# SSD scan: PSUM bank assignment of the second gate projection and the B transposes, with the matching PE waits

A Trainium2 kernel in raw Bass, reviewed for correctness before it was run.

## The reference

~~~python
import math
import jax, jax.numpy as jnp
from jax import lax
import numpy as np
D_MODEL = 1024
BATCH = 1
SEQ = 512
DEPTH = 2
N_MIXERS = 2
N_SSD_LAYERS = (DEPTH + 1) // 2
N_ATTN_LAYERS = DEPTH // 2
SSD_EXPAND = 2
SSD_D_INNER = SSD_EXPAND * D_MODEL
SSD_HEADDIM = 64
SSD_HEADS = SSD_D_INNER // SSD_HEADDIM
SSD_D_STATE = 128
SSD_GROUPS = 8
SSD_HPG = SSD_HEADS // SSD_GROUPS
SSD_CONV = 5
SSD_CHUNK = 128
SSD_GN = SSD_GROUPS * SSD_D_STATE
SSD_CONV_DIM = SSD_D_INNER + 2 * SSD_GN
SSD_IN_DIM = SSD_D_INNER + SSD_CONV_DIM + 2 * SSD_HEADS
ATTN_HEADS = 8
ATTN_HEAD_DIM = 64
ATTN_V_HEAD = 2 * ATTN_HEAD_DIM
ATTN_QK_DIM = ATTN_HEADS * 2 * ATTN_HEAD_DIM
ATTN_V_DIM = ATTN_HEADS * ATTN_V_HEAD
ATTN_IN_DIM = 2 * ATTN_QK_DIM + 2 * ATTN_V_DIM
Q_BLOCK = 128
REL_BUCKETS = 32
REL_MAX_DIST = 128
RMS_EPS = 1e-6
kernel_name = "bidir_hybrid_ssd_diffattn_trunk"
def rmsnorm(x, w):
    x32 = x.astype(jnp.float32)
    y = x32 * lax.rsqrt(jnp.mean(x32 * x32, axis=-1, keepdims=True) + RMS_EPS)
    return (y * w.astype(jnp.float32)).astype(x.dtype)
def t5_bucket(rel):
    nb = REL_BUCKETS // 2
    max_exact = nb // 2
    ret = (rel > 0).astype(jnp.int32) * nb
    n = jnp.abs(rel)
    nf = jnp.maximum(n, 1).astype(jnp.float32)
    large = max_exact + (jnp.log(nf / max_exact) / math.log(REL_MAX_DIST / max_exact)
                         * (nb - max_exact)).astype(jnp.int32)
    large = jnp.minimum(large, nb - 1)
    return ret + jnp.where(n < max_exact, n, large)
def ssd_chunked(xin, a, bm, cm):
    b, l, g, r, p = xin.shape
    c = l // SSD_CHUNK
    q = SSD_CHUNK
    X = xin.reshape(b, c, q, g, r, p)
    B = bm.reshape(b, c, q, g, SSD_D_STATE)
    C = cm.reshape(b, c, q, g, SSD_D_STATE)
    A = jnp.transpose(a.reshape(b, c, q, g, r), (0, 3, 4, 1, 2))
    a_cs = jnp.cumsum(A, axis=-1)
    seg = a_cs[..., :, None] - a_cs[..., None, :]
    mask = jnp.tril(jnp.ones((q, q), dtype=bool))
    L = jnp.where(mask, jnp.exp(jnp.minimum(seg, 0.0)), 0.0)
    y_diag = jnp.einsum('bclgn,bcsgn,bgrcls,bcsgrp->bclgrp', C, B, L, X)
    decay_states = jnp.exp(a_cs[..., -1:] - a_cs)
    states = jnp.einsum('bcsgn,bgrcs,bcsgrp->bcgrpn', B, decay_states, X)
    chunk_decay = jnp.exp(a_cs[..., -1])
    def step(carry, inp):
        s_c, d_c = inp
        new = carry * d_c[..., None, None] + s_c
        return new, carry
    init = jnp.zeros_like(states[:, 0])
    _, prev = lax.scan(step, init, (jnp.moveaxis(states, 1, 0), jnp.moveaxis(chunk_decay, -1, 0)))
    prev = jnp.moveaxis(prev, 0, 1)
    y_off = jnp.einsum('bclgn,bcgrpn,bgrcl->bclgrp', C, prev, jnp.exp(a_cs))
    return (y_diag + y_off).reshape(b, l, g, r, p).astype(xin.dtype)
def ssd_mixer(h, w_in, conv_w, conv_b, dt_bias, a_log, d_skip, norm_w, w_out):
    b, l, _ = h.shape
    proj = h @ w_in
    z, xbc, dt = jnp.split(proj, [SSD_D_INNER, SSD_D_INNER + SSD_CONV_DIM], axis=-1)
    half = SSD_CONV // 2
    xbc = lax.conv_general_dilated(xbc, conv_w[:, None, :], (1,), [(half, half)],
                                   dimension_numbers=('NWC', 'WIO', 'NWC'),
                                   feature_group_count=SSD_CONV_DIM)
    xbc = jax.nn.silu(xbc + conv_b)
    xs, bm, cm = jnp.split(xbc, [SSD_D_INNER, SSD_D_INNER + SSD_GN], axis=-1)
    xs = xs.reshape(b, l, SSD_GROUPS, SSD_HPG, SSD_HEADDIM)
    bm = bm.reshape(b, l, SSD_GROUPS, SSD_D_STATE)
    cm = cm.reshape(b, l, SSD_GROUPS, SSD_D_STATE)
    dt = jax.nn.softplus((dt.reshape(b, l, 2, SSD_HEADS) + dt_bias).astype(jnp.float32))
    a = -jnp.exp(a_log.astype(jnp.float32))
    def direction(d_idx, flip):
        dtg = dt[:, :, d_idx].reshape(b, l, SSD_GROUPS, SSD_HPG)
        xin = xs * dtg[..., None].astype(xs.dtype)
        aa = dtg * a[d_idx].reshape(SSD_GROUPS, SSD_HPG)
        B_, C_ = bm, cm
        if flip:
            xin, aa, B_, C_ = (jnp.flip(t, axis=1) for t in (xin, aa, B_, C_))
        y = ssd_chunked(xin, aa, B_, C_)
        return jnp.flip(y, axis=1) if flip else y
    y = direction(0, False) + direction(1, True) \
        + xs * d_skip.reshape(SSD_GROUPS, SSD_HPG)[:, :, None]
    y = y.reshape(b, l, SSD_D_INNER)
    y = rmsnorm(y * jax.nn.silu(z), norm_w)
    return y @ w_out
def diff_attn_mixer(h, w_in, q_norm, k_norm, lam_vec, subln, w_out, rel_bias, layer_idx):
    b, l, _ = h.shape
    proj = h @ w_in
    q, k, v, z = jnp.split(proj, [ATTN_QK_DIM, 2 * ATTN_QK_DIM, 2 * ATTN_QK_DIM + ATTN_V_DIM], axis=-1)
    q = rmsnorm(q.reshape(b, l, ATTN_HEADS, 2, ATTN_HEAD_DIM), q_norm) * (ATTN_HEAD_DIM ** -0.5)
    k = rmsnorm(k.reshape(b, l, ATTN_HEADS, 2, ATTN_HEAD_DIM), k_norm)
    v = v.reshape(b, l, ATTN_HEADS, ATTN_V_HEAD)
    lam_init = 0.8 - 0.6 * math.exp(-0.3 * layer_idx)
    lv = lam_vec.astype(jnp.float32)
    lam = jnp.exp(jnp.sum(lv[0] * lv[1])) - jnp.exp(jnp.sum(lv[2] * lv[3])) + lam_init
    nb = l // Q_BLOCK
    qblocks = jnp.moveaxis(q.reshape(b, nb, Q_BLOCK, ATTN_HEADS, 2, ATTN_HEAD_DIM), 1, 0)
    kpos = jnp.arange(l, dtype=jnp.int32)
    def block(args):
        qb, i = args
        qpos = i * Q_BLOCK + jnp.arange(Q_BLOCK, dtype=jnp.int32)
        bias = rel_bias[t5_bucket(kpos[None, :] - qpos[:, None])]
        bias = jnp.transpose(bias, (2, 0, 1)).astype(jnp.float32)
        s = jnp.einsum('bqhtd,bkhtd->bhtqk', qb, k).astype(jnp.float32) + bias[None, :, None]
        pr = jax.nn.softmax(s, axis=-1)
        attn = pr[:, :, 0] - lam * pr[:, :, 1]
        return jnp.einsum('bhqk,bkhe->bqhe', attn.astype(v.dtype), v)
    o = lax.map(block, (qblocks, jnp.arange(nb, dtype=jnp.int32)))
    o = jnp.moveaxis(o, 0, 1).reshape(b, l, ATTN_HEADS, ATTN_V_HEAD)
    o = rmsnorm(o, subln) * (1.0 - lam_init)
    o = o.reshape(b, l, ATTN_V_DIM) * jax.nn.silu(z)
    return o @ w_out
def setup_inputs(seed: int = 0) -> dict:
    key = jax.random.key(seed)
    ks = jax.random.split(key, 20)
    f32 = jnp.float32
    nrm = lambda k, shape, scale: jax.random.normal(k, shape, f32) * scale
    NS, NA = N_SSD_LAYERS, N_ATTN_LAYERS
    x = jax.random.normal(ks[0], (BATCH, SEQ, D_MODEL), f32)
    norm_w = 1.0 + nrm(ks[1], (DEPTH, D_MODEL), 0.1)
    ssd_w_in = nrm(ks[2], (NS, D_MODEL, SSD_IN_DIM), D_MODEL ** -0.5)
    ssd_conv_w = nrm(ks[3], (NS, SSD_CONV, SSD_CONV_DIM), SSD_CONV ** -0.5)
    ssd_conv_b = nrm(ks[4], (NS, SSD_CONV_DIM), 0.02)
    dt0 = jnp.exp(jax.random.uniform(ks[5], (NS, 2, SSD_HEADS), f32)
                  * (math.log(0.1) - math.log(0.001)) + math.log(0.001))
    ssd_dt_bias = dt0 + jnp.log(-jnp.expm1(-dt0))
    ssd_a_log = jnp.log(jax.random.uniform(ks[6], (NS, 2, SSD_HEADS), f32, 1.0, 16.0))
    ssd_d = 1.0 + nrm(ks[7], (NS, SSD_HEADS), 0.1)
    ssd_norm_w = 1.0 + nrm(ks[8], (NS, SSD_D_INNER), 0.1)
    ssd_w_out = nrm(ks[9], (NS, SSD_D_INNER, D_MODEL), SSD_D_INNER ** -0.5)
    attn_w_in = nrm(ks[10], (NA, D_MODEL, ATTN_IN_DIM), D_MODEL ** -0.5)
    attn_q_norm = 1.0 + nrm(ks[11], (NA, ATTN_HEAD_DIM), 0.1)
    attn_k_norm = 1.0 + nrm(ks[12], (NA, ATTN_HEAD_DIM), 0.1)
    attn_lambda = nrm(ks[13], (NA, 4, ATTN_HEAD_DIM), 0.1)
    attn_subln = 1.0 + nrm(ks[14], (NA, ATTN_V_HEAD), 0.1)
    attn_w_out = nrm(ks[15], (NA, ATTN_V_DIM, D_MODEL), ATTN_V_DIM ** -0.5)
    rel_bias = nrm(ks[16], (REL_BUCKETS, ATTN_HEADS), 0.5)
    return {"x": x, "norm_w": norm_w,
            "ssd_w_in": ssd_w_in, "ssd_conv_w": ssd_conv_w, "ssd_conv_b": ssd_conv_b,
            "ssd_dt_bias": ssd_dt_bias, "ssd_a_log": ssd_a_log, "ssd_d": ssd_d,
            "ssd_norm_w": ssd_norm_w, "ssd_w_out": ssd_w_out,
            "attn_w_in": attn_w_in, "attn_q_norm": attn_q_norm, "attn_k_norm": attn_k_norm,
            "attn_lambda": attn_lambda, "attn_subln": attn_subln, "attn_w_out": attn_w_out,
            "rel_bias": rel_bias}
def reference(x, norm_w, ssd_w_in, ssd_conv_w, ssd_conv_b, ssd_dt_bias, ssd_a_log, ssd_d,
              ssd_norm_w, ssd_w_out, attn_w_in, attn_q_norm, attn_k_norm, attn_lambda,
              attn_subln, attn_w_out, rel_bias):
    h = x
    for i in range(DEPTH):
        hn = rmsnorm(h, norm_w[i])
        j = i // N_MIXERS
        if i % N_MIXERS == 0:
            out = ssd_mixer(hn, ssd_w_in[j], ssd_conv_w[j], ssd_conv_b[j], ssd_dt_bias[j],
                            ssd_a_log[j], ssd_d[j], ssd_norm_w[j], ssd_w_out[j])
        else:
            out = diff_attn_mixer(hn, attn_w_in[j], attn_q_norm[j], attn_k_norm[j],
                                  attn_lambda[j], attn_subln[j], attn_w_out[j], rel_bias, i)
        h = h + out.astype(h.dtype)
    return h
_drawn_inputs = setup_inputs
def setup_inputs(seed=0):
    import zlib
    import numpy as np
    out = dict(_drawn_inputs(seed))
    spreads = {}
    factors = {'attn_q_norm': 3.129, 'attn_k_norm': 3.475, 'attn_lambda': 8.0}
    for name, (base, spread) in spreads.items():
        noise = np.random.default_rng([zlib.crc32(name.encode()), seed]).standard_normal(out[name].shape)
        drawn = base * np.exp(spread * noise) if base else spread * noise
        out[name] = __import__('jax').numpy.asarray(drawn.astype(out[name].dtype))
    for name, factor in factors.items():
        out[name] = (out[name] * factor).astype(out[name].dtype)
    return out
~~~

## The kernel before

This version passed the check below.

Parts that the change does not touch are left out, as marked.

~~~python
import math
from contextlib import ExitStack
from typing import NamedTuple
import numpy as np
import concourse.bass as bass
from concourse import mybir
F32 = mybir.dt.float32
F32R = mybir.dt.float32r
ALU = mybir.AluOpType
ACT = mybir.ActivationFunctionType
AXX = mybir.AxisListType.X
ds = bass.ds
P = 128
L = 512
NC = L // P
D = 1024
KT = D // P
EPS = 1e-6
RING = 4
AHEAD = 3
HEADS, HD, N = 32, 64, 128
GROUPS = 8
HPG = HEADS // GROUPS
GW = HPG * HD
DI = HEADS * HD
COL_X, COL_B, COL_C, COL_DT = DI, 2 * DI, 2 * DI + GROUPS * N, 2 * DI + 2 * GROUPS * N
TAPS = 5
CT = (DI + 2 * GROUPS * N) // P
GT = DI // P
SLOTS = 6
UNITS_SSD = GROUPS * SLOTS
UNITS_O1 = 2 * (DI // (2 * P))
AH = 8
SEG = 128
UPH = KT // 2
U_O1 = UNITS_SSD
U_AT = U_O1 + UNITS_O1
U_O2 = U_AT + AH * UPH
U_END = U_O2 + 2 * (AH // 2)
O2_UNITS = ((0, 0), (0, 1), (0, 2), (1, 0), (1, 1), (1, 2), (0, 3), (1, 3))
LAM_INIT = 0.8 - 0.6 * math.exp(-0.3 * 1)
BUCKETS, MAX_DIST = 32, 128
BW = 2 * L - P
# ... lines 44 to 46 left out
PC_END = PC_D + GT
# ... lines 48 to 78 left out
def build(nc, x, norm_w, ssd_w_in, ssd_conv_w, ssd_conv_b, ssd_dt_bias, ssd_a_log, ssd_d,
# ... lines 80 to 82 left out
    with stack:
        def sb(name, shape, dt=F32, where=stack):
            return where.enter_context(nc.sbuf_tensor(name, shape, dt))
        def sem(name):
            return stack.enter_context(nc.semaphore(name))
# ... lines 88 to 92 left out
        par = sb("par", [P, PC_END])
        ident = sb("ident", [P, P])
        upto = sb("upto", [P, P])
        from_ = sb("from_", [P, P])
# ... lines 97 to 103 left out
        x_dec = sb("x_dec", [P, 2, NC - 1, GW], F32, ssd)
        B_nat = sb("B_nat", [P, NC, N], F32, ssd)
        below = sb("below", [P, 2, P], F32, ssd)
        BT = sb("BT", [P, L], F32, ssd)
# ... lines 108 to 153 left out
        bank = [stack.enter_context(nc.psum_tensor(f"bank{i}", [P, L], F32)) for i in range(8)]
        acs_rows = nc.dram_tensor("acs_rows", (2 * HEADS, L), F32).ap()
        exp_rows = nc.dram_tensor("exp_rows", (2, HEADS, L), F32).ap()
        bias_rows = nc.dram_tensor("bias_rows", (AH, 2 * L), F32).ap()
# ... lines 158 to 231 left out
        par_rows = ((stage[:, 0:P], cw[0:P, :]),
                    (stage[0:32, P:2 * P], cw[P:P + 32, :]),
                    (stage[32:64, P:2 * P], ssd_conv_b.rearrange("a (t c) -> (a t) c", c=P)),
                    (stage[64:80, P:2 * P], ssd_norm_w.rearrange("a (t c) -> (a t) c", c=P)),
                    (stage[80:96, P:2 * P], norm_w.rearrange("a (t c) -> (a t) c", c=P)),
                    (stage[96:112, 2 * P:2 * P + 2], ssd_d.rearrange("a (t c) -> (a t) c", c=2)))
        o_chan = o_sq[:, :, :].rearrange("p c n -> p (c n)")
        u_last = o_nat[:, :, :].rearrange("p c n -> p (c n)")
        gate_ch = ztan[:, :, :].rearrange("p c n -> p (c n)")
        dtw_two = w_hi[:, 3, :].rearrange("p (k t n) -> p k t n", k=KT, t=2)
        dtw_raw = w_raw[:, 3, 0:KT * 2 * HEADS].rearrange("p (k n) -> p k n", k=KT)
        ln_part = bank[4][:, 0:NC * 2 * HEADS]
        u_part = bank[5][:, 0:NC * 2 * HEADS]
        a_part = bank[4][:, NC * 2 * HEADS:NC * 2 * HEADS + 2 * HEADS]
        f_rows = bias_fill[:, 0:2 * L]
        relb = bias_fill[:, 2 * L:2 * L + BUCKETS]
        def f32(ap):
            return ap.bitcast(F32)
        def flat(t):
            return t[:, :, :, :].rearrange("p c d n -> p (c d n)")
        def flat3(t):
            return (t if isinstance(t, bass.AP) else t[:, :, :]).rearrange("p c n -> p (c n)")
        def by_block(b):
            return b[:, :].rearrange("p (c n) -> p c n", c=NC)
        def by_dir(t):
            return t[:, :, :, :].rearrange("p c d n -> p c (d n)")
        def pair(k):
            return prev[:, k, :, :].rearrange("p d n -> p (d n)")
        def state_banks(g):
            return (4, 6, 7) if isinstance(g, int) and g == GROUPS - 1 else (4, 2, 3)
        def off_part(g, n):
            if isinstance(g, int) and g == GROUPS - 1:
                return n // 2, n % 2, bank[4 + n % 2]
            return n % 2, n // 2, bank[(2, 4, 3, 5)[n]]
        def off_cols(d):
            return slice(P, L) if d == 0 else slice(0, L - P)
        def conv_bank(m, half, slot):
            if isinstance(m, int) and m < 0 and slot > 3:
                return bank[2] if slot == 4 else bank[7]
            return bank[5] if slot == 0 else bank[ssd_unit(m, half, slot).c % 2]
        def conv_tile(it, slot):
            return (None, None, it * 2, it * 2 + 1, it + GT, it + (GT + GROUPS))[slot]
        oT_hi_flat = oT_hi[:, :, :].rearrange("p t n -> p (t n)")
        oT_lo_flat = oT_lo[:, :, :].rearrange("p t n -> p (t n)")
        def after(eng, s, n):
            if not (isinstance(n, int) and n <= 0):
                eng.wait_ge(s, n)
        def load_rows(queue, g):
            after(queue, diag_done, g * 4)
            if isinstance(g, int) and g == 0:
                queue.wait_ge(rows_out, 16)
            for d in range(2):
                src = acs_rows[ds(g * HPG + d * HEADS, HPG), :]
                queue.dma_start(rows[:, d * HPG:(d + 1) * HPG, :], src.partition_broadcast(P))\
                    .then_inc(rows_in, 16)
        @block.sync
        def _(sp):
            def free_raw(u):
                after(sp, lo_done, u.plus(1 - RING).u)
            def ssd_loads(m, half, slots=range(SLOTS)):
                it = m * 2 + 1 + half
                for slot in slots:
                    col = (it * GW + (slot * P - GW), it * GW + (slot * P - GW), it * GW + COL_X,
                           it * GW + COL_X + P, it * N + COL_B, it * N + COL_C)[slot]
                    u = ssd_unit(m, half, slot)
                    free_raw(u)
                    sp.dma_start(w_raw_k[u.slot], win[:, :, ds(col, P)]).then_inc(raw_in[u.slot], 16)
            for c in range(NC):
                sp.dma_start(xs[:, c, :], x_rows[:, c, :]).then_inc(x_in[c], 16)
            ssd_loads(-1, 1, range(2, 3))
            sp.dma_start(w_raw[:, 3, 0:KT * 2 * HEADS].rearrange("p (k n) -> p k n", k=KT),
                         win[:, :, COL_DT:COL_DT + 2 * HEADS]).then_inc(dtw_in, 16)
            ssd_loads(-1, 1, range(3, 5))
            sp.wait_ge(dtw_lo, 1)
            ssd_loads(-1, 1, range(5, 6))
            ssd_loads(0, 0, range(3))
            sp.wait_ge(rows_sb, 1)
            sp.dma_start(acs_rows, tmp[0:2 * HEADS, :]).then_inc(rows_out, 16)
            sp.wait_ge(erows_sb, 1)
            for d in range(2):
# ... lines 312 to 327 left out
            for n in range(UNITS_O1):
                if n == 8:
                    sp.wait_ge(diag_done, 4 * GROUPS)
                    for c in range(NC):
                        sp.dma_start(h[:, c, :], x_rows[:, c, :]).then_inc(xres_in, 16)
# ... lines 333 to 344 left out
            def head_loads(m, half):
                if not (isinstance(m, int) and m < 0):
                    load_bias(m, half)
                for p in range(UPH):
# ... lines 349 to 373 left out
        def _(pool):
# ... lines 375 to 380 left out
            nc.gpsimd.memset(from_[:, :], 1.0)
            own(nc.gpsimd.memset(ident[:, :], 0.0))
            nc.gpsimd.affine_select(out=ident[:, :], in_=ident[:, :], compare_op=ALU.not_equal, fill=1.0,
                                    base=0, pattern=[[-1, P]], channel_multiplier=1).then_inc(consts, 1)
            nc.gpsimd.affine_select(out=upto[:, :], in_=upto[:, :], compare_op=ALU.is_ge, fill=0.0,
# ... lines 386 to 388 left out
            pool.wait_ge(consts, 1)
            nc.gpsimd.tensor_tensor(fold[:, :], ident[:, 0:2 * HEADS], ident[:, 2 * HEADS:P], ALU.add)
            own(nc.gpsimd.memset(below[:, :, :], 0.0))
            nc.gpsimd.affine_select(out=below[:, 0, :], in_=below[:, 0, :], compare_op=ALU.is_ge, fill=-1.0e30,
# ... lines 393 to 441 left out
            def ssd_iteration(m, half, slots=range(SLOTS), scan=True):
                last_g = isinstance(m, int) and m * 2 + half == GROUPS - 1
                for slot in range(SLOTS):
                    if slot == 0 and last_g:
                        scale_x_dec(GROUPS - 1)
                    if slot in slots:
                        if slot == 0 and last_g:
                            pool.wait_ge(gs_done, 2)
                        split_lo(ssd_unit(m, half, slot).plus(AHEAD))
                    if scan and slot == 0 and not last_g:
                        scale_x_dec(m * 2 + half)
                    if scan and slot > 3 and slot in slots:
                        mask_rows(m * 2 + 1 + half, range(2 * slot - 8, 2 * slot - 6))
                    if scan and slot == 2 and not (isinstance(m, int) and m * 2 + half == 0):
                        squares(m * 2 + half - 1)
            ssd_iteration(-1, 1, range(2, 5), scan=False)
# ... lines 458 to 470 left out
            for n in range(UNITS_O1):
                if n == 6:
                    squares(GROUPS - 1)
                split_lo(fixed(U_O1 + n + AHEAD))
                if n == 1:
# ... lines 476 to 500 left out
            def head_iteration(m, half, it=None):
                def has(back):
                    return it is None or 0 <= it - back < AH
                for s in range(8):
                    if s == 0 and has(1):
# ... lines 506 to 541 left out
        def _(act):
            own = Own(act, own_a)
            def split_hi(u):
                s = u.slot
                act.wait_ge(raw_in[s], u.loaded)
                after(act, unit_done, u.plus(1 - RING).u)
                if isinstance(u.m, int) and u.u == 3:
                    act.wait_ge(dt_mm, 1)
                nc.scalar.copy(w_hi[:, s, :], w_raw[:, s, :]).then_inc(hi_done, 1)
            for dst, src in par_rows[:3]:
                act.dma_start(dst, src).then_inc(par_in, 16)
# ... lines 553 to 565 left out
            act.wait_ge(dtw_in, 16)
            nc.scalar.copy(dtw_two[:, :, 0, :], dtw_raw).then_inc(dtw_hi, 1)
            act.wait_ge(par_done, 1)
            for k in range(KT):
# ... lines 570 to 595 left out
                                     bias=par[:, ds(t + PC_B, 1)],
                                     scale=par[:, ds(t + (PC_W + TAPS // 2 * CT), 1)]).then_inc(evac, 1)
            def tanh(m, half, slot):
                u = ssd_unit(m, half, slot)
                act.wait_ge(conv_done, (m * 2 + 1 + half) * 4 + (slot - 1))
                nc.scalar.activation(conv_bank(m, half, slot)[:, :], c_acc[:, u.c % 2, :], ACT.Tanh).then_inc(tan_done, 1)
            def squares(g):
                for j in range(2):
                    act.wait_ge(g_done, g * 2 + j + 1)
                    after(act, sq_done, g * 2 + j - 1)
                    nc.scalar.activation(sq[:, j, :], gT_flat[:, ds((g * 2 + j) * L, L)], ACT.Square)\
                        .then_inc(sq_in, 1)
            def scan_ops(g, slot, half):
                if slot == 0:
                    after(act, diag_done, g * 4)
                    for i in range(2):
                        act.wait_ge(tr_done, g * 4 + i + 1)
                        nc.scalar.copy(x_nat[:, 2 * i:2 * i + 2, :].rearrange("p c w -> p (c w)"),
                                       bank[2 + i][:, :]).then_inc(x_nat_in, 1)
                last_g = isinstance(g, int) and g == GROUPS - 1
                if slot == 1 and not last_g:
                    copy_b(g)
                if slot == 2:
                    act.wait_ge(st_done, g * 3 + 1)
                    after(act, off_done, g * 4)
                    nc.scalar.copy(pair(0), bank[state_banks(g)[0]][:, :]).then_inc(prev0_in, 1)
                first = isinstance(g, int) and g == 0
                for r in ((0,) if first else (2,), (1, 2, 3) if first else (3,), (), (), (), ())[slot]:
                    exps(g, r)
            def load_decay(g):
                after(act, g_done, g * 2)
                if isinstance(g, int) and g == 0:
                    act.wait_ge(erows_out, 32)
                for i in range(2):
                    act.dma_start(edec[i * HD:(i + 1) * HD, :, :, :].rearrange("p j d l -> p (j d) l"),
                                  exp_rows[i][ds(g * 4, 4), :].partition_broadcast(HD)).then_inc(edec_in, 16)
            def copy_b(g):
                act.wait_ge(tr_done, g * 4 + 3)
                after(act, st_done, g * 3)
                nc.scalar.copy(B_nat[:, :, :].rearrange("p c w -> p (c w)"), bank[4][:, :])\
                    .then_inc(x_nat_in, 1)
            def exps(g, r):
                if isinstance(g, int) and g == 0:
                    act.wait_ge((mask_first, mask_second)[r // 2], r % 2 + 1)
                    act.wait_ge(silu_done, 4)
                else:
                    act.wait_ge(mask_done, (g - 1) * HPG + r + 1)
                if r < 2:
                    after(act, g_done, g * 2 - 1 + r)
                else:
                    act.wait_ge(sum_done, g * HPG + r - 1)
                for d in range(2):
                    for c in range(NC):
                        part = rows[:, d * HPG + r, c * P:(c + 1) * P]
                        dst = bank[6 + r % 2][:, c * P:(c + 1) * P] if d else part
                        ins = nc.scalar.activation(dst, part, ACT.Exp, bias=da[:, c, d, ds(g * HPG + r, 1)])
                ins.then_inc(exp_done, 1)
            def next_hi(k):
                act.wait_ge(hT_done, k + 1)
                nc.scalar.activation(hn_hi[:, k, :], bank[k][:, :], ACT.Copy,
                                     scale=par[:, PC_N1 + k:PC_N1 + k + 1]).then_inc(hT_hi, 1)
            def gated_hi(t):
                if t == 0:
                    act.wait_ge(unit_done, UNITS_SSD)
                act.wait_ge(g_done, t + 1)
                after(act, gs_done, t - KT + 1)
                dst = hn_hi[:, t, :] if t < KT else oT_hi[:, t - KT, :]
                nc.scalar.activation(dst, gT[:, t, :], ACT.Copy,
                                     scale=par[:, PC_NS + t:PC_NS + t + 1]).then_inc(gs_hi, 1)
            def ssd_iteration(m, half, slots=range(SLOTS), scan=True):
                last_g = isinstance(m, int) and m * 2 + half == GROUPS - 1
                for slot in range(SLOTS):
                    if slot == 1 and last_g:
                        gated_hi(0)
                        evacuate(m, half, slot)
                        gated_hi(1)
                        copy_b(GROUPS - 1)
                        split_hi(ssd_unit(m, half, slot).plus(AHEAD))
                        gated_hi(2)
                        gated_hi(3)
                    elif slot in slots:
                        split_hi(ssd_unit(m, half, slot).plus(AHEAD))
                        evacuate(m, half, slot)
                    if scan and slot == 5 and slot in slots:
                        exps(m * 2 + 1 + half, 0)
                    if scan:
                        scan_ops(m * 2 + half, slot, half)
                    if scan and slot == 1 and not (isinstance(m, int) and m * 2 + half == 0):
                        squares(m * 2 + half - 1)
                    if scan and slot == 1:
# ... lines 686 to 701 left out
            act.wait_ge(acs_t, 1)
            nc.scalar.copy(tmp[0:2 * HEADS, :], bank[5][0:2 * HEADS, :]).then_inc(rows_sb, 1)
            nc.scalar.activation(sq[0:2 * HEADS, 0, :], bank[5][0:2 * HEADS, :], ACT.Exp).then_inc(erows_sb, 1)
            tanh(-1, 1, 3)
            act.wait_ge(sp_a, 5)
            for k in range(2):
                nc.scalar.copy(dec2[:, k, 0, :], etot[:, 1 + k, 0, :])
                ins = nc.scalar.copy(dec2[:, k, 1, :], etot[:, 2 - k, 1, :])
            ins.then_inc(dec_in, 1)
            split_hi(ssd_unit(-1, 1, 4).plus(AHEAD))
# ... lines 712 to 721 left out
            for n in range(UNITS_O1):
                if n == 6:
                    squares(GROUPS - 1)
                for t in range(2 * n + 2 if n else GT, min(2 * n + 4, GT)):
                    gated_hi(t)
# ... lines 727 to 750 left out
            def probs_hi(hd, q):
                act.wait_ge(t_done, hd * NC + q + 1)
                if q == 0:
                    after(act, pv_done, hd)
                nc.scalar.copy(aT_hi[:, :, q * P:(q + 1) * P], by_block(bank[6])).then_inc(at_hi, 1)
            def stage_ops(m, half, s, has):
                it = m * 2 + 2 + half
                one, two = (half + 1) % 2, half
                if s == 0 and has(3):
                    act.wait_ge(pv_done, it - 2)
                    after(act, og_done, it - 3)
                    nc.scalar.copy(o_chan[:, :], bank[7][:, :]).then_inc(o_copied, 1)
                if s == 1 and has(2):
                    probs_hi(it - 2, 1)
                    exps(it - 2, 2, two)
                if s == 2:
                    if has(1):
                        act.wait_ge(qkvz_in, it * NC)
                        after(act, pv_done, it - 2)
                        nc.scalar.copy(v_hi[:, one, :, :], qkvz[:, :, 2 * SEG:3 * SEG]).then_inc(v_hi_done, 1)
                        after(act, gate_done, it - 1)
                        nc.scalar.activation(ztan[:, :, :], qkvz[:, :, 3 * SEG:4 * SEG], ACT.Tanh, scale=0.5)\
# ... lines 773 to 779 left out
                if s == 4 and has(1):
                    for j in range(2):
# ... lines 782 to 786 left out
                        else:
                            nc.scalar.copy(qT_hi[:, 1, :], bank[5][:, :]).then_inc(qk_hi, 1)
                if s == 5:
                    if has(3):
# ... lines 791 to 797 left out
                if s == 7:
                    if has(0):
                        if not (isinstance(it, int) and it == 0):
                            act.wait_ge(unit_done, it * UPH + (U_AT + UPH))
                        after(act, tqk_done, it * 2)
                        after(act, v_lo_done, it)
                        after(act, gate_done, it)
                        for c in range(NC):
                            if isinstance(it, int) and it == 0 and c < NC - 1:
                                act.wait_ge(row_mm, c + 1)
                            elif isinstance(it, int) and it == 0:
                                act.wait_ge(unit_done, U_AT + UPH)
                            nc.scalar.activation(qkvz[:, c, :], bank[c][:, :], ACT.Copy,
# ... lines 811 to 814 left out
            def head_iteration(m, half, it=None):
                def has(back):
                    return it is None or 0 <= it - back < AH
                for s in range(8):
                    if s % 2 == 0:
# ... lines 820 to 826 left out
            def o_copy(hd):
                act.wait_ge(pv_done, hd + 1)
                act.wait_ge(og_done, hd)
                nc.scalar.copy(o_chan[:, :], bank[7][:, :]).then_inc(o_copied, 1)
            def o_square(hd):
                act.wait_ge(o_back, hd + 1)
# ... lines 833 to 836 left out
            def partial_sum(c):
                if c < NC - 1:
                    act.wait_ge(part_mm, c + 1)
                else:
                    act.wait_ge(unit_done, U_O2 + 3)
                nc.scalar.copy(partial[c], bank[c][:, :]).then_inc(part_in, 1)
            split_hi(fixed(U_O2 + 3))
            o_copy(AH - 3)
            act.wait_ge(qkvz_in, AH * NC)
            nc.scalar.copy(v_hi[:, 1, :, :], qkvz[:, :, 2 * SEG:3 * SEG]).then_inc(v_hi_done, 1)
            act.wait_ge(gate_done, AH - 1)
            nc.scalar.activation(ztan[:, :, :], qkvz[:, :, 3 * SEG:4 * SEG], ACT.Tanh, scale=0.5).then_inc(ztan_done, 1)
# ... lines 849 to 856 left out
            act.wait_ge(tqk_done, AH * 2)
            nc.scalar.copy(qT_hi[:, 1, :], bank[5][:, :]).then_inc(qk_hi, 1)
            o_hi(AH - 3)
            probs_hi(AH - 2, 3)
# ... lines 861 to 881 left out
            act.wait_ge(u_done, 1)
            nc.scalar.copy(oT_hi[:, AH - 1, :], u_last).then_inc(ot_hi, 1)
            nc.scalar.activation(o_chan[:, :], bank[7][:, :], ACT.Square).then_inc(o_sqd, 1)
            act.wait_ge(k6_mm, NC)
            act.wait_ge(part_done, NC)
            nc.scalar.copy(partial[NC - 1], bank[4 + NC - 1][:, :]).then_inc(part_in, 1)
        @block.vector
        def _(dve):
            own = Own(dve, own_v)
            V = nc.vector
# ... lines 892 to 1095 left out
            OWN_V = 2 * (4 * (TAPS - 2) + 3 + 6)
# ... lines 1097 to 1235 left out
            def head_iteration(m, half, it=None):
                def has(back):
                    return it is None or 0 <= it - back < AH
                for s in range(8):
                    if s == 4 and has(1):
# ... lines 1241 to 1244 left out
            OWN_H = 2 * (4 * (1 + 2) + 2)
# ... lines 1246 to 1333 left out
            for hf in (1, 0):
                for c in range(NC):
                    dve.wait_ge(out_mm, (1 - hf) * NC + c + 1)
                    if hf == 0 and c < NC - 1:
                        dve.wait_ge(k6_in, c + 1)
                    elif hf == 0:
                        dve.wait_ge(part_done, NC + 1)
                    else:
# ... lines 1342 to 1346 left out
        def _(pe):
            T = nc.tensor
# ... lines 1349 to 1357 left out
            for _ in range(20):
                T.transpose(bank[6][:, 0:P], ident[:, :], ident[:, :])
            pe.wait_ge(consts, 2)
            pe.wait_ge(par_in, 48)
            pe.wait_ge(par_in_p, 48)
            pe.wait_ge(par_fix, 1)
            T.transpose(bank[7][:, 0:P], stage[:, 0:P], ident[:, :])
            T.transpose(bank[7][:, P:P + 112], stage[0:112, P:2 * P], ident[0:112, 0:112]).then_inc(par_t, 1)
            def x_columns(c, ks):
                pe.wait_ge(hn_nat, c + 1)
                for k in ks:
                    if c == NC - 1 and k == KT // 2:
                        pe.wait_ge(hn_half, 1)
                    ins = T.transpose(bank[k][:, c * P:(c + 1) * P], xs[:, c, k * P:(k + 1) * P], ident[:, :])
                    if c == NC - 1:
                        ins.then_inc(hn_t, 1)
# ... lines 1374 to 1383 left out
            for k in range(KT):
                pe.wait_ge(hn_done, k + 1)
                if k == 0:
                    x0_high(0)
                    pe.wait_ge(dtw_lo, 1)
                    pe.wait_ge(hn_done, 2)
                for n, b in enumerate((hn_hi, hn_lo)):
                    ins = T.matmul(bank[1][:, :], w_hi[:, 3, k * P:(k + 1) * P], b[:, k, :],
                                   start=k == 0 and n == 0, stop=k == KT - 1 and n == 1)
                if k == KT - 1:
                    ins.then_inc(dt_mm, 1)
                if k:
                    x0_high(k)
            def dt_columns():
                pe.wait_ge(dt_sb, 1)
                for c in range(NC):
                    ins = T.matmul(bank[3][:, c * 2 * HEADS:(c + 1) * 2 * HEADS], tmp[:, c * P:(c + 1) * P],
                                   fold[:, :], start=True, stop=True)
                ins.then_inc(dt_t, 1)
            def acs_sums():
                pe.wait_ge(sp_v, 3)
                for d, mask in enumerate((upto, from_)):
                    T.matmul(bank[6][:, d * P:(d + 1) * P], mask[:, :], da[:, :, d, :], start=True, stop=True)
                T.matmul(bank[6][:, 256:512], ones[:, :], flat(da), start=True, stop=True).then_inc(acs_mm, 1)
            def acs_columns():
                pe.wait_ge(acs_sb, 1)
                for c in range(NC):
                    ins = T.transpose(bank[5][0:2 * HEADS, c * P:(c + 1) * P],
                                      acs[:, c, :, :].rearrange("p d n -> p (d n)"), ident[:, :])
                ins.then_inc(acs_t, 1)
            def project(m, half, slot, at=None, between=None):
                u = ssd_unit(m, half, slot)
                pe.wait_ge(lo_done, u.u + 1)
                if slot == 0:
                    after(pe, off_used, (m * 2 + half) * 4)
                    if isinstance(m, int) and m == 0 and half == 0:
                        pe.wait_ge(erows_sb, 1)
                elif isinstance(m, int) and u.u < SLOTS:
                    after(pe, silu_done, u.u - 3)
                else:
                    pe.wait_ge(silu_done, u.u - 1)
                for k in range(KT):
                    w = tuple(t[:, u.slot, k * P:(k + 1) * P] for t in (w_hi, w_lo))
                    ins = product(conv_bank(m, half, slot)[:, :], w, (hn_hi[:, k, :], hn_lo[:, k, :]), k == 0, k == KT - 1)
                    if k == at:
                        between()
                ins.then_inc(unit_done, 1)
            def scan_ops(g, slot, half):
                last_g = isinstance(g, int) and g == GROUPS - 1
                if slot == 0:
                    if isinstance(g, int) and g == 0:
                        pe.wait_ge(silu_done, 3)
                    else:
                        pe.wait_ge(silu_done, g * SLOTS + 2)
                    after(pe, off_used, g * 4)
                    for i in range(2):
                        for c in (2 * i, 2 * i + 1):
                            for j in range(2):
                                ins = T.transpose(bank[2 + i][:, (c % 2) * GW + j * P:(c % 2) * GW + (j + 1) * P],
                                                  xT[:, half, j, c * P:(c + 1) * P], ident[:, :])
                        ins.then_inc(tr_done, 1)
                if slot == 1:
                    if isinstance(g, int) and g == 0:
                        pe.wait_ge(erows_sb, 1)
                        pe.wait_ge(sp_a, 6)
                    pe.wait_ge(silu_done, g * SLOTS + 5)
                    for c in range(NC):
                        ins = T.transpose(bank[4][:, c * P:(c + 1) * P], BT[:, c * P:(c + 1) * P], ident[:, :])
                    ins.then_inc(tr_done, 1)
                    for c in range(NC):
                        ins = T.matmul(bank[5][:, c * P:(c + 1) * P], BT[:, c * P:(c + 1) * P],
                                       CTr[:, c * P:(c + 1) * P], start=True, stop=True)
                    ins.then_inc(tr_done, 1)
                if slot == 2:
                    pe.wait_ge(xdec_done, g * 2 + 2)
                    pe.wait_ge(x_nat_in, g * 3 + 3)
                    after(pe, g_done, g * 2)
                    if last_g:
                        pe.wait_ge(sum_done, g * HPG + HPG)
                    for k in range(3):
                        b = bank[state_banks(g)[k]]
                        for d, (c, i) in enumerate(((k, k), (3 - k, 2 - k))):
                            ins = T.matmul(b[:, d * GW:(d + 1) * GW], B_nat[:, c, :], x_dec[:, d, i, :],
                                           start=True, stop=True)
                        ins.then_inc(st_done, 1)
                if slot == 3:
                    pe.wait_ge(m_done, g * HPG + HPG)
                    if last_g:
                        pe.wait_ge(prev_done, g + 1)
                    for j in range(2):
                        for c in range(NC):
                            for i in range(2):
                                r = 2 * j + i
                                ins = T.matmul(bank[6 + j][i * HD:(i + 1) * HD, c * P:(c + 1) * P],
                                               x_nat[:, c, r * HD:(r + 1) * HD], rows[:, r, c * P:(c + 1) * P],
                                               start=True, stop=True)
                                if c == NC - 1:
                                    ins.then_inc(diag_done, 1)
                if slot == 3 or slot == 4 and last_g:
                    pe.wait_ge(prev_done, g + 1)
                    for n in range(4) if not last_g else range(2) if slot == 3 else range(2, 4):
                        d, j, b = off_part(g, n)
                        if slot == 4:
                            pe.wait_ge(off_used, g * 4 + n - 1)
                        for k in range(3):
                            c = (k + 1, 2 - k)[d]
                            ins = T.matmul(b[:, c * P:(c + 1) * P], prev[:, k, d, j * P:(j + 1) * P],
                                           CTr[:, c * P:(c + 1) * P], start=True, stop=True)
                        ins.then_inc(off_done, 1)
            def out_half(u, first_bank, kp, last, ready=None):
                for kk in range(2):
                    k = 2 * kp + kk
                    if ready is not None:
                        pe.wait_ge(ready, k + 1)
                    w = tuple(t[:, u.slot, kk * 512:kk * 512 + 512] for t in (w_hi, w_lo))
# ... lines 1499 to 1517 left out
            def out_unit(n):
                hf, kp = divmod(n, UNITS_O1 // 2)
                u = fixed(U_O1 + n)
                if n == 0:
                    pe.wait_ge(silu_done, UNITS_SSD)
                    pe.wait_ge(x_nat_in, (GROUPS - 1) * 3 + 2)
                pe.wait_ge(lo_done, u.u + 1)
                if hf == 1 and kp == 0:
# ... lines 1526 to 1530 left out
            def next_t(k):
                for c in range(NC):
                    ins = T.transpose(bank[k][:, c * P:(c + 1) * P], h[:, c, k * P:(k + 1) * P], ident[:, :])
                ins.then_inc(hT_done, 1)
            def ssd_iteration(m, half, slots=range(SLOTS), scan=True):
                beside = isinstance(m, int) and m * 2 + half == GROUPS - 1
                for slot in range(SLOTS):
                    if slot in slots:
                        project(m, half, slot)
                    elif beside:
                        out_unit(slot - 2)
                    if scan:
# ... lines 1543 to 1561 left out
            for n in range(SLOTS - 2, UNITS_O1):
                out_unit(n)
                if n == 6:
                    pe.wait_ge(sq_done, 2 * GROUPS)
                    for c in range(NC):
                        ins = T.matmul(bank[4][:, c:c + 1], sq_acc[:, c * P:(c + 1) * P], ones[:, 0:1],
# ... lines 1568 to 1600 left out
            def probs_t(hd, q):
                pe.wait_ge(a_done, hd * NC + q + 1)
                after(pe, at_lo, hd * NC + q)
                for c in range(NC):
                    ins = T.transpose(bank[6][:, c * P:(c + 1) * P], am[:, q % 2, c * P:(c + 1) * P], ident[:, :])
                ins.then_inc(t_done, 1)
            def values(hd, par_):
# ... lines 1608 to 1614 left out
            def o_natural(hd):
                pe.wait_ge(o_copied, hd + 1)
                for c in range(NC):
                    ins = T.transpose(bank[7][:, c * P:(c + 1) * P], o_chan[:, c * P:(c + 1) * P], ident[:, :])
                ins.then_inc(o_back, 1)
            def o_channels(hd):
                pe.wait_ge(og_done, hd + 1)
                for c in range(NC):
                    ins = T.transpose(bank[7][:, c * P:(c + 1) * P], o_nat[:, c, :], ident[:, :])
                ins.then_inc(ot_done, 1)
            def qk_channels(hd):
                pe.wait_ge(qk_ready, hd + 1)
                after(pe, smax, hd * NC)
                for j in range(2):
                    for c in range(NC):
                        ins = T.transpose(bank[4 + j][:, c * P:(c + 1) * P],
                                          qkvz[:, c, j * SEG:(j + 1) * SEG], ident[:, :])
                    ins.then_inc(tqk_done, 1)
            def stage_ops(m, half, s, has):
# ... lines 1634 to 1660 left out
            def out2(n, kk, rows_, done=None):
# ... lines 1662 to 1669 left out
                for c in rows_:
                    if n == 3 and kk == 0:
                        pe.wait_ge(part_in, c + 1)
                    ins = product(bank[(4 if n == 6 else 0) + c][:, :], col((oT_hi, oT_lo), k, c), w,
                                  k in (0, AH - 1) or n == 6, k >= AH - 2 or (n == 2 and kk == 1))
                if done is not None:
                    ins.then_inc(done, 1)
            every = range(NC)
            def head_iteration(m, half, it=None):
                def has(back):
                    return it is None or 0 <= it - back < AH
                for s in range(8):
                    if it == 0 and s == 4:
# ... lines 1683 to 1716 left out
            for c in every:
                ins = T.transpose(bank[7][:, c * P:(c + 1) * P], ztan[:, c, :], ident[:, :])
            ins.then_inc(gate_t, 1)
            out2(2, 1, (2,), part_mm)
# ... lines 1721 to 1761 left out
INPUTS = ["x", "norm_w", "ssd_w_in", "ssd_conv_w", "ssd_conv_b", "ssd_dt_bias", "ssd_a_log", "ssd_d",
          "ssd_norm_w", "ssd_w_out", "attn_w_in", "attn_q_norm", "attn_k_norm", "attn_lambda",
          "attn_subln", "attn_w_out", "rel_bias"]
def kernel(**inputs):
# ... lines 1766 to 1771 left out
    for name in INPUTS:
        a = _np.ascontiguousarray(inputs[name])
        arrays[f"in_{name}"] = a
        args.append(nc.dram_tensor(f"in_{name}", a.shape, _mybir.dt.from_np(a.dtype), kind="ExternalInput").ap())
    out = nc.dram_tensor("out", arrays["in_x"].shape, _mybir.dt.float32, kind="ExternalOutput").ap()
# ... lines 1777 to 1780 left out
~~~

## The change

The change swaps two PSUM roles inside each SSD group. The second z projection (slot 1) moves from the alternating conv bank to bank 4, and the B transposes move from bank 4 to bank 1. Slot 1 then no longer shares a bank with the previous C projection, so PE can drop its `silu_done` wait and start that projection while the C unit is still in its convolution and SiLU. The last group keeps the old layout because its output-projection units run beside the scan.

~~~diff
--- before.py
+++ after.py
@@ -267,9 +267,13 @@
             return slice(P, L) if d == 0 else slice(0, L - P)
         def conv_bank(m, half, slot):
             if isinstance(m, int) and m < 0 and slot > 3:
                 return bank[2] if slot == 4 else bank[7]
+            if slot == 1 and not (isinstance(m, int) and m * 2 + half == GROUPS - 1):
+                return bank[4]
             return bank[5] if slot == 0 else bank[ssd_unit(m, half, slot).c % 2]
+        def bt_bank(g):
+            return bank[4 if isinstance(g, int) and g == GROUPS - 1 else 1]
         def conv_tile(it, slot):
             return (None, None, it * 2, it * 2 + 1, it + GT, it + (GT + GROUPS))[slot]
         oT_hi_flat = oT_hi[:, :, :].rearrange("p t n -> p (t n)")
         oT_lo_flat = oT_lo[:, :, :].rearrange("p t n -> p (t n)")
@@ -631,9 +635,9 @@
                                   exp_rows[i][ds(g * 4, 4), :].partition_broadcast(HD)).then_inc(edec_in, 16)
             def copy_b(g):
                 act.wait_ge(tr_done, g * 4 + 3)
                 after(act, st_done, g * 3)
-                nc.scalar.copy(B_nat[:, :, :].rearrange("p c w -> p (c w)"), bank[4][:, :])\
+                nc.scalar.copy(B_nat[:, :, :].rearrange("p c w -> p (c w)"), bt_bank(g)[:, :])\
                     .then_inc(x_nat_in, 1)
             def exps(g, r):
                 if isinstance(g, int) and g == 0:
                     act.wait_ge((mask_first, mask_second)[r // 2], r % 2 + 1)
@@ -1419,9 +1423,9 @@
                     if isinstance(m, int) and m == 0 and half == 0:
                         pe.wait_ge(erows_sb, 1)
                 elif isinstance(m, int) and u.u < SLOTS:
                     after(pe, silu_done, u.u - 3)
-                else:
+                elif slot > 1 or isinstance(m, int) and m * 2 + half == GROUPS - 1:
                     pe.wait_ge(silu_done, u.u - 1)
                 for k in range(KT):
                     w = tuple(t[:, u.slot, k * P:(k + 1) * P] for t in (w_hi, w_lo))
                     ins = product(conv_bank(m, half, slot)[:, :], w, (hn_hi[:, k, :], hn_lo[:, k, :]), k == 0, k == KT - 1)
@@ -1447,9 +1451,9 @@
                         pe.wait_ge(erows_sb, 1)
                         pe.wait_ge(sp_a, 6)
                     pe.wait_ge(silu_done, g * SLOTS + 5)
                     for c in range(NC):
-                        ins = T.transpose(bank[4][:, c * P:(c + 1) * P], BT[:, c * P:(c + 1) * P], ident[:, :])
+                        ins = T.transpose(bt_bank(g)[:, c * P:(c + 1) * P], BT[:, c * P:(c + 1) * P], ident[:, :])
                     ins.then_inc(tr_done, 1)
                     for c in range(NC):
                         ins = T.matmul(bank[5][:, c * P:(c + 1) * P], BT[:, c * P:(c + 1) * P],
                                        CTr[:, c * P:(c + 1) * P], start=True, stop=True)
~~~

## The check

The check is the build for the chip, then a run in the instruction-level simulator with its race detector on. The run must end, and the outputs must be finite and agree with the reference within bounds. The ways it can end:

A. it passes
B. a data race: two accesses to the same memory (SBUF, PSUM or DRAM) that nothing orders, a PSUM bank conflict among them
C. a semaphore race: a wait that different increments can meet, or an increment or clear that is not ordered with a wait and can change what the wait sees
D. deadlock or hang: instructions wait on each other for ever, whether the build finds the cycle, the simulator stops, or the run times out
E. NaN or inf turns up in an output or on the way
F. wrong values: finite, but they differ from the reference by more than the check allows
G. a read of memory that was never written or still holds another tile's data, or an access out of bounds
H. the build refuses the kernel: no space, an operand or instruction that the hardware rules do not allow, or a check of the builder such as low-precision accumulation
I. the chip stops the program with an error

## The review, before the run

**Unit numbering.** `u.u == 3` is slot 5 of the prologue, so unit (g, slot) is 6g+4+slot. Slot 0 is 6g+4, slot 1 is 6g+5, slot 2 is 6g+6 and slot 3 is 6g+7. `silu_done >= n` covers units 0 to n-1.

**Bank 1, new home of the B transposes: safe.**
- For g of 1 or more the previous owner is slot 5 of the previous iteration, unit 6g+3, taking the odd conv bank as bank 1; for g=0 it is prologue slot 3, unit 1. Before transposing, PE waits `silu_done, g * SLOTS + 5`, which covers it.
- The reader is ACT in `copy_b`, after `tr_done, g * 4 + 3`.
- The next writer is the slot 3 projection. It comes after `scan_ops` slot 2, which waits `x_nat_in, g * 3 + 3`, and `copy_b` makes the third increment.
- Slot 2 projects into bank 0.

**Bank 4, projection against earlier users: safe in the steady state.** Group g-1 leaves its off part n=1 in bank 4. The slot 0 projection of group g already waits `off_used` to 4g, earlier in PE order.

**Bank 4 at g=0: doubtful.** The prologue keeps `ln_part` and `a_part` there. The old first writer stood behind `pe.wait_ge(sp_a, 6)`. That wait is still in `scan_ops` slot 1, but the new first writer, `project` slot 1, runs before it. `lo_done >= 6` requires `split_hi` of unit 5, which ACT issues after `act.wait_ge(sp_a, 5)`. Whether that covers the sixth step depends on lines not shown.

**Bank 4, slot 1 projection against the state matmuls: least trusted.** For every group but the last, `state_banks(g)` is `(4, 2, 3)`. The k=0 state matmul in `scan_ops` slot 2 therefore overwrites bank 4 one slot after the z projection lands there.

The z tile is released by `silu_done`. The slot 0 case shows this: the B·C product into bank 5 needs count 6g+5, exactly the count that includes slot 0. The SiLU multiply, presumably on DVE, still needs z from PSUM after ACT has taken its tanh. Reusing bank 4 therefore needs `silu_done >= 6g+6`.

Besides those in `scan_ops` slot 1, which ask `silu_done` for no more than 6g+5, the PE waits before the state write are:
- `project` slot 2: `silu_done >= u.u - 1` = 6g+5. This stops at slot 0 and is one short.
- `xdec_done >= 2g+2`: Pool calls `scale_x_dec` in its slot 0, with no visible tie to slot 1's SiLU.
- `x_nat_in >= 3g+3`: ACT order puts `evacuate` of slot 1 before `copy_b`, so ACT's own read is ordered. `copy_b` waits only on `tr_done` and `st_done`, so DVE's read is not.
- `g_done >= 2g`: this is the previous group's gating.
- `lo_done`: weight splitting three units ahead.

The first wait that covers unit 6g+5 is `project` slot 3, at 6g+6, after the state matmuls. For g=0 the numbers are: the SiLU of unit 5 makes the count 6, while PE enters the state write with only 5 required. In the old layout slot 1 sat in bank 1, whose next writer was slot 3, so 6g+6 was enough.

The slot 2 projection takes time and may usually hide this, but no semaphore orders the pair. The Trainium skill's PSUM page says to guard by bank and quadrant, since TensorE writing against a VectorE read there is a collision.

**Other checks.**
- Last group: `conv_bank`, `bt_bank` and the restored wait all select the old arrangement, and the int tests agree. Safe.
- The dropped slot 1 wait protected only the old bank. `scan_ops` slot 1 waits for more straight after. Safe.
- No wait or increment was added, so no new deadlock or miscount.
- Shapes, dtypes and start/stop flags are unchanged, each bank is [128, 512] fp32, and the arithmetic is the same.

An ordering through hidden code, such as DVE producing part of `x_dec` after slot 1's SiLU, is the main way this could pass.

Chances: A 18%, B 74%, C 1%, D 1%, E 1%, F 3%, G 1%, H 1%, I 0%.

Forecast: B

## The result

The version failed with a data race.

~~~text
PsumBankConflict: PSUM bank conflict (core 0): PE WRITE(bank4) and the earlier DVE READ(bank4) both use PSUM bank 4, partitions 0-31, and nothing orders them: the earlier instruction is DVE instruction #58 and engine PE is only synchronized with DVE instructions through #56. Two engines may not access one 2048-byte PSUM bank within the same 32-partition quadrant at the same time, reads included and whether or not their bytes overlap (here partitions 0-127 on DVE and 0-127 on PE): the bank is one single-ported RAM per partition and the hardware does not arbitrate. On trn2 the NEFF runs to completion and NRT reports TRAINIUM_NC_ERROR_TYPE_PSUM_COLLISION (NRT_EXEC_COMPLETED_WITH_ERR, code 1004), a colliding read can return corrupted data and a colliding Activation or DVE write is mostly dropped; measured for every pairing of a PE write, an Activation read or write and a DVE read or write in one block, clean across quadrants and across banks. Order the two with a semaphore wait, or put them on different banks. (neuron-cc's scheduler fences such pairs, in a pass concourse does not run; Tile serializes the accesses to each PSUM bank.)
Prior Instruction I-3145 : DVE TensorScalarPtr wait:S[tan_done]>=6 out=[dt.float32@zT_set+512:[[1024, 128], [1, 512]]] in=[dt.float32@c_tan_set:[[512, 128], [1, 512]], 1, dt.float32@bank4_set:[[512, 128], [1, 512]]] op0=AluOpType.add reverse0=False op1=AluOpType.mult reverse1=False apply_transpose=False is_tensor_scalar_addr=False is_scalar_tensor_tensor=True is_tensor_tensor_scan=False negate_second_output=False  update:S[silu_done]++1
Current Instruction I-5306 :  PE Matmult wait:S[x_nat_in]>=3 out=[dt.float32@bank4_set:[[512, 128], [1, 256]]] in=[dt.float32@x_dec_set:[[1536, 128], [1, 256]], dt.float32@B_nat_set:[[512, 128], [1, 128]]] start_tensor_calc=True stop_tensor_calc=True tile_size=(128, 128) tile_position=(0, 0) 
~~~

## The repair

A later version passed the same check. Against the failing version:

~~~diff
--- before.py
+++ after.py
@@ -1453,18 +1453,20 @@
                     pe.wait_ge(silu_done, g * SLOTS + 5)
                     for c in range(NC):
                         ins = T.transpose(bt_bank(g)[:, c * P:(c + 1) * P], BT[:, c * P:(c + 1) * P], ident[:, :])
                     ins.then_inc(tr_done, 1)
                     for c in range(NC):
                         ins = T.matmul(bank[5][:, c * P:(c + 1) * P], BT[:, c * P:(c + 1) * P],
                                        CTr[:, c * P:(c + 1) * P], start=True, stop=True)
                     ins.then_inc(tr_done, 1)
                 if slot == 2:
+                    if not last_g:
+                        pe.wait_ge(silu_done, g * SLOTS + 6)
                     pe.wait_ge(xdec_done, g * 2 + 2)
                     pe.wait_ge(x_nat_in, g * 3 + 3)
                     after(pe, g_done, g * 2)
                     if last_g:
                         pe.wait_ge(sum_done, g * HPG + HPG)
                     for k in range(3):
                         b = bank[state_banks(g)[k]]
                         for d, (c, i) in enumerate(((k, k), (3 - k, 2 - k))):
                             ins = T.matmul(b[:, d * GW:(d + 1) * GW], B_nat[:, c, :], x_dec[:, d, i, :],
~~~

## Why

**The lines at fault.** The change moves the slot 1 z projection of every group but the last into bank 4:

`if slot == 1 and not (isinstance(m, int) and m * 2 + half == GROUPS - 1):`
`return bank[4]`

Bank 4 is also the first state bank of those groups, because `state_banks(g)` returns `(4, 2, 3)`. The waits in front of the state matmuls stayed as they were.

**Before the change.** Bank 4 held the B transposes at that point, and their reader was the ACT copy in `copy_b`. That copy raises `x_nat_in`, so `pe.wait_ge(x_nat_in, g * 3 + 3)` ordered the read ahead of the state write. The z tile lay in an alternating conv bank. The wait values fit bank 1, whose next writer is the slot 3 projection. That projection waits `silu_done` to `u.u - 1`, which is 6g+6.

**After the change.** The reader to wait for is the DVE multiply that takes z from bank 4. The tool shows it: it waits `S[tan_done]>=6`, reads `bank4_set`, writes `zT_set+512` (the second z tile) and raises `silu_done`.

Units number from 0 at prologue slot 2, since `u.u == 3` falls at prologue slot 5. Slot 0 of g=0 is then unit 4 and slot 1 is unit 5, whose SiLU makes the sixth count.

**Order of events at g=0.**
1. `project` slot 1 (unit 5) writes z to bank 4.
2. `scan_ops` slot 1 waits `silu_done` to 5, which covers units 0 to 4.
3. `project` slot 2 is unit 6. It takes the `slot > 1` branch and again waits `silu_done` to 5.
4. `scan_ops` slot 2 waits `xdec_done` to 2 and `x_nat_in` to 3. `after` emits no wait for `g_done` at 0.
5. The first state matmul writes bank 4 while count 6 is not required.

The tool's PE instruction carries `S[x_nat_in]>=3`, which is g=0. Its output is 256 columns of bank 4, matching k=0, d=0. The message says PE is synchronized with DVE only through #56, while the read is #58. Which PE wait supplies #56 is not shown.

**The repair.** It adds, at the head of `scan_ops` slot 2:

`if not last_g:`
`pe.wait_ge(silu_done, g * SLOTS + 6)`

Count 6g+6 includes unit 6g+5, and the increment sits on the DVE instruction that reads bank 4. The wait therefore holds the state write until that read has completed. ACT's tanh of z, whose line is left out, presumably reads the same bank; the DVE multiply waits on `tan_done`, so that read would be covered as well.

This is a cure, since it supplies the missing order. The condition is right: the last group keeps B in bank 4 and z in its old bank, so `x_nat_in` still protects it.

**Lines not involved.** The repair leaves `bt_bank`, the new source in `copy_b` and the narrowed branch `elif slot > 1 or isinstance(m, int) and m * 2 + half == GROUPS - 1:` alone, and the check passed with them. The narrowed branch is not even reached at slot 1 of g=0, where the `u.u < SLOTS` branch applies. The prologue's `ln_part` and `a_part` in bank 4 are also untouched, and no race on them was reported in the passing run.

**Not settled.** Only g=0 is reported. The `silu_done` counts have the same form for the other groups up to the last. There, however, `after` also emits the `g_done` wait, and the DVE lines that would show whether it covers the read are left out; no run shows those groups failing. Whether the late read would have produced wrong values in the simulator is also not shown, nor is the repair's cost in time.

## On a chip

It can do harm on a chip, because at g=0 no semaphore keeps the PE write off bank 4 while DVE still reads z there. The Trainium skill's PSUM page says that a matmul write and a VectorE read in one bank and quadrant at the same time raise a collision error, and that the reader mostly gets wrong data; a write that lands before the read would also replace z, in the first 256 columns for d=0 and in the other 256 for d=1. How often the slot 2 projection's run time would hide this on silicon is not shown.

## The review in hindsight

The review named the fault and its letter. The deciding step was to take bank 4's new tenant, find the next writer from `state_banks(g)`, and go through the PE waits between the two, with counts for the semaphores. It found `project` slot 2 requiring only 6g+5 where the z tile needs 6g+6.

It also did not accept `x_nat_in` as cover. It saw that `evacuate` before `copy_b` in ACT order accounts for ACT's own read and leaves DVE's read open. The tool's pair is exactly that DVE read against the state write at g=0. The counts 5 and 6 that the review gave follow from the code; the message does not print them.

Its second doubt, the prologue's use of bank 4 behind `pe.wait_ge(sp_a, 6)`, was left open because of lines not printed. The repaired version passed without touching that order, so it was not a fault the check sees.

The statement that z formerly sat in bank 1 was made without derivation. The printed wait values support one bank shared by these slots: slot 1 waited for slot 5 of the iteration before, and slot 3 waits for slot 1. That its number is 1 rests on `u.c`, whose definition is not printed.

## What to carry to other kernels

When two tiles swap PSUM banks, list for each bank every new reader and the next writer, and check that the writer is ordered after each of those readers, by the semaphore it raises or through a later wait. A wait that protected the old tenant may follow a different engine: here `x_nat_in` covered an ACT copy, while the new tenant's last reader was on DVE. Compare counts exactly, since 6g+5 and 6g+6 differ by precisely the tile at stake.
